# A change to a kernel

A Trainium2 kernel in raw Bass. Each change is traced through the code before it is run; then its result is given, and at the end why.

## The inputs

From the reference program:

~~~python
D_MODEL = 1024
BATCH = 1
SEQ = 512
DEPTH = 1
HEAD_DIM = 64
A_Q_HEADS = 6
A_KV_HEADS = 2
A_GROUPS = A_Q_HEADS // A_KV_HEADS
B_Q_HEADS = 6
B_KV_HEADS = 2
B_GROUPS = B_Q_HEADS // B_KV_HEADS
M_HEADS = 4
N_MEM = 256
GRID_W = 64
Q_BLOCK = 128
WINDOW = 128
ROPE_THETA = 10000.0
N_BRANCHES = 3
N_EXPERTS = 32
TOP_K = 4
D_EXPERT = D_MODEL
SWIGLU_ALPHA = 1.702
SWIGLU_LIMIT = 7.0
MOE_BLOCK = 128
EPS = 1e-6
A_Q = A_Q_HEADS * HEAD_DIM
A_KV = A_KV_HEADS * HEAD_DIM
B_Q = B_Q_HEADS * HEAD_DIM
B_KV = B_KV_HEADS * HEAD_DIM
M_Q = M_HEADS * HEAD_DIM
GATE_W = N_BRANCHES * D_MODEL
IN_WIDTH = A_Q + 2 * A_KV + B_Q + 2 * B_KV + M_Q + GATE_W
kernel_name = "hybrid_gated_gqa_window_memory_moe_encoder"
_drawn_inputs = setup_inputs
def setup_inputs(seed: int = 0) -> dict:
    key = jax.random.key(seed)
    ks = jax.random.split(key, 24)
    f32 = jnp.float32
    w = lambda k, shape, fan_in: jax.random.normal(k, shape, f32) * fan_in ** -0.5
    gain = lambda k, shape: 1.0 + 0.02 * jax.random.normal(k, shape, f32)
    small = lambda k, shape, sc: sc * jax.random.normal(k, shape, f32)
    L = DEPTH
    return {
        "x": jax.random.normal(ks[0], (BATCH, SEQ, D_MODEL), f32),
        "mem": jax.random.normal(ks[1], (BATCH, N_MEM, D_MODEL), f32),
        "norm_mix": gain(ks[2], (L, D_MODEL)),
        "w_in": w(ks[3], (L, D_MODEL, IN_WIDTH), D_MODEL),
        "q_norm_a": gain(ks[4], (L, HEAD_DIM)),
        "k_norm_a": gain(ks[5], (L, HEAD_DIM)),
        "sink_b": small(ks[6], (L, B_Q_HEADS), 0.5),
        "norm_mem": gain(ks[7], (L, D_MODEL)),
        "w_mem_kv": w(ks[8], (L, D_MODEL, 2 * M_Q), D_MODEL),
        "w_branch_a": w(ks[9], (L, A_Q, D_MODEL), A_Q),
        "w_branch_b": w(ks[10], (L, B_Q, D_MODEL), B_Q),
        "w_branch_m": w(ks[11], (L, M_Q, D_MODEL), M_Q),
        "w_out": w(ks[12], (L, D_MODEL, D_MODEL), D_MODEL),
        "norm_ffn": gain(ks[13], (L, D_MODEL)),
        "w_router": w(ks[14], (L, D_MODEL, N_EXPERTS), D_MODEL),
        "b_router": small(ks[15], (L, N_EXPERTS), 0.01),
        "w_gate_up": w(ks[16], (L, N_EXPERTS, D_MODEL, 2 * D_EXPERT), D_MODEL),
        "b_gate_up": small(ks[17], (L, N_EXPERTS, 2 * D_EXPERT), 0.02),
        "w_down": w(ks[18], (L, N_EXPERTS, D_EXPERT, D_MODEL), D_EXPERT),
        "b_down": small(ks[19], (L, N_EXPERTS, D_MODEL), 0.02),
        "norm_final": gain(ks[20], (D_MODEL,)),
    }
def setup_inputs(seed=0):
    import zlib
    import numpy as np
    out = dict(_drawn_inputs(seed))
    spreads = {}
    factors = {'norm_mix': 3.018,
     'q_norm_a': 6.422,
     'k_norm_a': 7.023,
     'sink_b': 61.576,
     'norm_mem': 5.471,
     'b_gate_up': 18.361,
     'b_down': 21.312,
     'norm_final': 8.678,
     'norm_ffn': 4.428,
     'b_router': 6.634}
    for name, (base, spread) in spreads.items():
        noise = np.random.default_rng([zlib.crc32(name.encode()), seed]).standard_normal(out[name].shape)
        drawn = base * np.exp(spread * noise) if base else spread * noise
        out[name] = __import__('jax').numpy.asarray(drawn.astype(out[name].dtype))
    for name, factor in factors.items():
        out[name] = (out[name] * factor).astype(out[name].dtype)
    return out
~~~

## The kernel

This version passes the check below. Parts that the changes do not touch are left out, as marked.

~~~python
from contextlib import ExitStack
import numpy as np
import concourse.bass as bass
from concourse import mybir
ALU = mybir.AluOpType
ACT = mybir.ActivationFunctionType
AX_X = mybir.AxisListType.X
F32 = mybir.dt.float32
F32R = mybir.dt.float32r
BF16 = mybir.dt.bfloat16
I32 = mybir.dt.int32
U32 = mybir.dt.uint32
P = 128
D = 1024
SEQ = 512
TB = SEQ // P
KD = D // P
N_MEM = 256
MB = N_MEM // P
HD = 64
N_Q = 6
GROUPS = 3
M_HEADS = 4
GRID_W = 64
EPS = 1e-6
SCALE = HD ** -0.5
MASKED = -1e30
N_EXP = 32
# ... lines 29 to 33 left out
NJ = MAX_JOBS + MAX_JOBS % 2 + 1
QA, KA, VA = 0, 384, 512
QB, KB, VB = 640, 1024, 1152
QM, GATES = 1280, 1536
COLS = 512
# ... lines 39 to 41 left out
def constants():
# ... lines 43 to 54 left out
    cols = np.zeros((P, 8), np.float32)
# ... lines 56 to 61 left out
    before = (p[:, None] < p[None, :]).astype(np.float32)
    counter = np.broadcast_to(p[None, :].astype(np.float32), (P, P))
    mask_prev = np.where(p[None, :] >= p[:, None], 0.0, MASKED)
    mask_next = np.where(p[None, :] <= p[:, None], 0.0, MASKED)
    fixed = np.concatenate([np.eye(P), counter, cols, before, mask_prev, mask_next], 1)
    return np.ascontiguousarray(fixed.astype(np.float32)), np.ascontiguousarray(rope.astype(np.float32))
class Tally:
    def __init__(self, eng, sem, start=0):
        self.eng, self.sem, self.n = eng, sem, start
# ... lines 71 to 73 left out
    def link(self, ins):
        self.inc(ins)
        self.eng.wait_ge(self.sem, self.n)
def encoder_kernel(nc, x, mem, norm_mix, w_in, q_norm_a, k_norm_a, sink_b, norm_mem, w_mem_kv,
# ... lines 78 to 80 left out
    with ctx:
        KIB = 1024
        base = -(-nc.sbuf_base // 32) * 32
        ctx.enter_context(nc.sbuf_tensor("whole_sbuf", [P, (nc.sbuf_usable_end - base - 64) // 4], F32))
        def sb(name, shape, dt, at):
            return nc.alloc_sbuf_tensor_at(name, shape, dt, offset=base + at)
        def sem(name):
            return ctx.enter_context(nc.semaphore(name))
        wh = [sb(f"w_high{i}", [P, UNIT], F32R, at) for i, at in enumerate((0, 16 * KIB, 128 * KIB))]
        wl = [sb(f"w_low{i}", [P, UNIT], F32R, at) for i, at in enumerate((32 * KIB, 48 * KIB, 144 * KIB))]
# ... lines 91 to 98 stand in the diff
        y_hi = sb("y_hi", [P, KD, SEQ], F32R, 96 * KIB)
        y_lo = sb("y_lo", [P, KD, SEQ], F32R, 112 * KIB)
        h_hi = sb("h_hi", [P, KD, SEQ], F32R, 128 * KIB)
        h_lo = sb("h_lo", [P, KD, SEQ], F32R, 144 * KIB)
        mem_hi = sb("mem_hi", [P, KD, N_MEM], F32R, 160 * KIB)
        mem_lo = sb("mem_lo", [P, KD, N_MEM], F32R, 168 * KIB)
        y_t = sb("y_t", [P, KD, SEQ], F32, 160 * KIB)
        kv_mem = sb("kv_mem", [P, MB, COLS], F32, 166 * KIB)
        merged = sb("merged", [P, TB, D], F32, 160 * KIB)
# ... lines 108 to 119 left out
        gate_sb = sb("gate_sb", [P, TB, COLS], F32, 176 * KIB)
        gated = sb("gated", [P, 2, COLS], F32, 184 * KIB)
        x2 = sb("x2", [P, TB, D], F32, 176 * KIB)
        ffn_gain = sb("ffn_gain", [P, D], F32, 192 * KIB)
        at = 198 * KIB
        def small(name, shape, dt):
            nonlocal at
            t = sb(name, shape, dt, at)
            size = int(np.prod(shape[1:])) * (2 if dt == BF16 else 4)
# ... lines 129 to 134 stand in the diff
        row_ms = small("row_ms", [P, 8], F32)
        row_rt = small("row_rt", [P, 8], F32)
        row_rstd = small("row_rstd", [P, 8], F32)
# ... lines 138 to 147 left out
        ident = sb("ident", [P, P], F32, 206 * KIB)
        counter = sb("counter", [P, P], F32, 206 * KIB + 512)
        cols = sb("cols", [P, 8], F32, 206 * KIB + 1024)
# ... lines 151 to 156 left out
        before = small("before", [P, P], F32)
# ... lines 158 to 209 left out
        ps = ctx.enter_context(nc.psum_tensor("ps", [P, 8, 512], F32))
        h2_rows = nc.dram_tensor("h2_rows", (SEQ + SLOTS, D), F32).ap()
        x_rows = nc.dram_tensor("x_rows", (SEQ + SLOTS, D), F32).ap()
        x_in = [sem(f"x_in{t}") for t in range(TB)]
        mem_in = sem("mem_in")
        const_in = sem("const_in")
        gains_in = sem("gains_in")
        rope_in = sem("rope_in")
        rope_b_in = sem("rope_b_in")
# ... lines 219 to 224 stand in the diff
        ones_ready = sem("ones_ready")
        pool_chain = sem("pool_chain")
        dve_chain = sem("dve_chain")
# ... lines 228 to 234 stand in the diff
        wh_done = sem("wh_done")
        wl_done = sem("wl_done")
        wl_pool = sem("wl_pool")
        gemm_ps = sem("gemm_ps")
        proj_done = sem("proj_done")
# ... lines 240 to 256 left out
        gate_done = sem("gate_done")
        gated_done = sem("gated_done")
        merge_done = sem("merge_done")
        mt_ps = sem("mt_ps")
        m_hi_done = sem("m_hi_done")
        m_lo_done = sem("m_lo_done")
# ... lines 263 to 312 left out
        w_in_k = w_in[0].rearrange("(k p) n -> p k n", p=P)
        w_kv_k = w_mem_kv[0].rearrange("(k p) n -> p k n", p=P)
# ... lines 315 to 335 stand in the diff
                return [(r, w_out_k[:, :, (u - 16) * COLS:(u - 15) * COLS])]
            half, branch = (u - 4) // 2 // 3, (u - 4) // 2 % 3
            if u % 2 == 0:
                c = GATES + branch * D + half * COLS
                return [(r, w_in_k[:, :, c:c + COLS])]
            n = slice(half * COLS, (half + 1) * COLS)
# ... lines 342 to 346 left out
        BANK = [0 if u == 3 else 4 * (u % 2) for u in range(18)]
# ... lines 348 to 350 left out
        for n in UNIT_TB:
            GEMMS.append(GEMMS[-1] + n)
        RAW_BASE, loads = [], [0, 0]
        for u in range(UNITS):
            loads[u % 2] += 16 * len(unit_parts(u))
            RAW_BASE.append(loads[u % 2])
        def halves(u):
# ... lines 358 to 371 stand in the diff
        HEADS = [("a", GROUPS * g + j, g, j) for g in range(2) for j in range(GROUPS)]
        HEADS += [("m", m // 2 + GROUPS * (m % 2), m % 2, 6 + m // 2) for m in range(M_HEADS)]
        HEADS += [("b", GROUPS * g + j, g, GROUPS + j) for g in range(2) for j in range(GROUPS)]
        NH = len(HEADS)
        FIRST = {n: "amb".index(HEADS[n][0]) for n in range(NH) if n == 0 or HEADS[n][0] != HEADS[n - 1][0]}
        FIRST_B = M_HEADS + N_Q
        WIDTH = {"m": N_MEM, "a": SEQ, "b": 3 * P}
        PAIRS = (GROUPS, M_HEADS // 2, GROUPS)
# ... lines 380 to 382 left out
        def window(qb):
            lo, hi = max(qb - 1, 0), min(qb + 2, TB)
# ... lines 385 to 406 left out
        def wait_low(eng, i, m):
            for parts, done, start in ((POOL_PARTS, wl_pool, 0), (DVE_PARTS, wl_done, W1)):
                if m % PARTS in parts:
                    eng.wait_ge(done, i * (2 * len(parts)) + (start + m // PARTS * len(parts) + parts.index(m % PARTS) + 1))
# ... lines 411 to 413 left out
        block = ctx.enter_context(nc.Block())
        @block.sync
# ... lines 416 to 430 stand in the diff
            sp.dma_start(rope_sb[:].rearrange("p a t d -> p (a t d)"), rope[:, 0:W_ROPE // 2]).then_inc(rope_in, 16)
            for h in range(8):
                gain = q_norm_a if h < N_Q else k_norm_a
                sp.dma_start(head_gain[:, h, :], gain.to_broadcast([P, HD])).then_inc(rope_in, 16)
            sp.dma_start(sinks[:], sink_b.to_broadcast([P, N_Q])).then_inc(rope_in, 16)
            for u in range(2, UNITS):
                load_unit(u)
                if u == 5:
                    sp.wait_ge(gemm_ps, GEMMS[4])
                    sp.dma_start(rope_b[:].rearrange("p a t d -> p (a t d)"), rope[:, W_ROPE // 2:]).then_inc(rope_b_in, 16)
            sp.wait_ge(y_ps, NH)
            sp.dma_start(ffn_gain[:], norm_ffn.to_broadcast([P, D])).then_inc(router_in, 16)
            sp.wait_ge(gemm_ps, GEMMS[16])
            sp.dma_start(router_w[:], w_router[0].rearrange("(k p) e -> p k e", p=P)).then_inc(router_in, 16)
            sp.dma_start(router_b[:], b_router[0].rearrange("(e a) -> e a", a=1)).then_inc(router_in, 16)
            sp.dma_start(before[:], fixed[:, 2 * P + 8:3 * P + 8]).then_inc(router_in, 16)
# ... lines 447 to 482 left out
            sp.dma_start(final_gain[:], norm_final.rearrange("(a n) -> a n", a=1).to_broadcast([P, D])).then_inc(fgain_in, 16)
            for t in range(TB):
                sp.wait_ge(out_ready, t + 1)
                sp.dma_start(out[0, t * P:(t + 1) * P, :], xf[:, t, :]).then_inc(out_done, 16)
# ... lines 487 to 529 stand in the diff
                for j in range(PAIRS[b]):
                    act.wait_ge(qk_ps, PREP_BANKS[b] + j + 1)
                    nc.scalar.activation(q_t[0:HD, j, :], ps[0:HD, 4 + j, :], ACT.Copy).then_inc(qk_low, 1)
                act.wait_ge(qk_ps, PREP_BANKS[b + 1])
                nc.scalar.activation(k_t[:], ps[:, 4 + PAIRS[b], :], ACT.Copy).then_inc(qk_low, 1)
            def exps(n):
                kind = HEADS[n][0]
                w = WIDTH[kind]
                for half in range(2):
                    act.wait_ge(max_ready, 2 * n + half + 1)
                    for qb in range(2 * half, 2 * half + 2):
                        if n:
                            act.wait_ge(pt_ps, TB * (n - 1) + qb + 1)
                        nc.scalar.activation(probs[:, qb, 0:w], ps[:, qb, 0:w], ACT.Exp, bias=neg_max[:, n % 2, qb:qb + 1],
                                             scale=SCALE, accum_out=row_sum[:, n % 2, qb:qb + 1]).then_inc(exp_done, 1)
# ... lines 545 to 548 left out
            def take_probs_t(n):
# ... lines 550 to 552 left out
                for qb in range(TB):
                    act.wait_ge(pt_ps, TB * n + qb + 1)
                    lo, hi = window(qb)[:2] if kind == "b" else (0, WIDTH[kind] // P)
                    nc.scalar.activation(probs_t[:, lo:hi, qb * P:(qb + 1) * P],
                                         ps[:, 4 + qb % 2, 0:(hi - lo) * P].rearrange("p (c q) -> p c q", q=P),
                                         ACT.Copy).then_inc(pt_done, 1)
            def take_y(n):
                half, chunk = HEADS[n][2:]
                act.wait_ge(y_ps, n + 1)
                nc.scalar.activation(y_t[HD * half:HD * (half + 1), chunk, :], ps[HD * half:HD * (half + 1), 6 + n % 2, :],
                                     ACT.Copy).then_inc(y_done, 1)
# ... lines 564 to 570 stand in the diff
                if n + 1 in FIRST:
                    take_y(n)
                    act.wait_ge(score_ps, TB * (n + 1))
# ... lines 574 to 576 left out
                    exps(n + 1)
                    take_y(n)
                else:
# ... lines 580 to 597 stand in the diff
                    act.wait_ge(sq2_done, t)
                nc.scalar.activation(ps[:, 2:4, :], x2[:, t, :].rearrange("p (a n) -> p a n", a=2), ACT.Square,
                                     accum_out=row_ss[:, t:t + 1]).then_inc(sq2_done, 1)
                act.wait_ge(ms2_ready, t + 1)
                nc.scalar.activation(row_rt[:, t:t + 1], row_ms[:, t:t + 1], ACT.Sqrt).then_inc(rt2_ready, 1)
            for t in range(TB):
# ... lines 604 to 606 left out
                nc.scalar.activation(h2_t[:, 0:4, :], ps[:, 0, :].rearrange("p (k m) -> p k m", k=4),
                                     ACT.Copy).then_inc(h2t_a, 1)
            for t in range(TB):
                act.wait_ge(top_ready, t + 1)
                nc.scalar.activation(top_e[:, t, :], top_v[:, t, 0:TOP_K], ACT.Exp, bias=top_neg[:, t:t + 1],
                                     accum_out=top_sum[:, t:t + 1]).then_inc(top_exp, 1)
# ... lines 613 to 628 left out
            with act.Fori(0, n_pairs) as i:
                for b in range(2):
# ... lines 631 to 647 left out
                    for n in range(2):
                        nc.scalar.activation(y_sb[:, n * COLS:(n + 1) * COLS], ps[:, 4 + n, :], ACT.Copy,
                                             scale=slot_gate[:, b:b + 1]).then_inc(y_ready, 1)
# ... lines 651 to 657 left out
        def _(pool):
# ... lines 659 to 699 left out
            with pool.Fori(0, n_pairs) as i:
                for b in range(2):
# ... lines 702 to 712 left out
                    nc.gpsimd.indirect_dma_start(out=x_rows, out_offset=bass.IndirectOffsetOnAxis(ap=slot_row[:, b:b + 1], axis=0),
                                                 in_=y_sb[:], in_offset=None, compute_op=ALU.add).then_inc(added, 16)
            pool.wait_ge(added, n_pairs * 32 + 16)
            for s in range(2):
                pool.wait_ge(xg_in[s], n_pairs * 16 + 16 * (1 - s))
# ... lines 718 to 754 stand in the diff
                step.inc(nc.vector.tensor_tensor(heads[t], heads[t],
                                                 head_ss[:, 8 * t:8 * t + 8].rearrange("p (h a) -> p h a", a=1).to_broadcast([P, 8, HD]), ALU.mult))
            dve.wait_ge(dve_chain, step.n)
            for t in range(TB):
                step.inc(nc.vector.tensor_tensor(heads[t], heads[t], head_gain[:], ALU.mult))
# ... lines 760 to 796 left out
            def normalise(n, half):
# ... lines 798 to 805 left out
                for qb in range(2 * half, 2 * half + 2):
                    p = probs[:, qb, 0:WIDTH[kind]]
                    nc.vector.tensor_scalar(p, p, row_inv[:, n % 2, qb:qb + 1], None, ALU.mult).then_inc(probs_ready, 1)
            dve.wait_ge(q_zero, 1)
            for n in range(NH):
# ... lines 811 to 818 left out
                if n < TB:
                    dve.wait_ge(proj_done, 3 * TB)
                    if n == 0:
                        dve.wait_ge(rope_b_in, 16)
                    rotate(n, QB, rope_b, rope_b_cos, rope_b_sin, 1)
# ... lines 824 to 832 stand in the diff
                    m = merged[:, t, half * COLS:(half + 1) * COLS]
                    if branch == 0:
                        nc.vector.tensor_tensor(m, ps[:, 4 + t, :], gate_sb[:, t, :], ALU.mult).then_inc(gated_done, 1)
                        continue
                    adds = TB * (2 * half + branch - 1) + t
                    if adds:
                        dve.wait_ge(merge_done, adds)
# ... lines 840 to 849 stand in the diff
                    dve.wait_ge(gemm_ps, GEMMS[16 + n] + t + 1)
                    v = x2[:, t, n * COLS:(n + 1) * COLS]
                    nc.vector.tensor_tensor(v, v, ps[:, 4 * n + t, :], ALU.add).then_inc(x2_done, 1)
# ... lines 853 to 855 left out
                    nc.vector.tensor_scalar(row_ms[:, t:t + 1], row_ss[:, t:t + 1], 1.0 / D, EPS, ALU.mult, ALU.add).then_inc(ms2_ready, 1)
# ... lines 857 to 860 left out
                    nc.vector.scalar_tensor_tensor(out=h2[:, t, :], in0=x2[:, t, :], scalar=row_rstd[:, t:t + 1], in1=ffn_gain[:],
                                                   op0=ALU.mult, op1=ALU.mult).then_inc(h2_done, 1)
            for t in range(TB):
# ... lines 864 to 868 left out
                nc.vector.tensor_scalar(logits_t[:, t, :], ps[0:N_EXP, 4 + t, 0:P], router_b[:, 0:1], None, ALU.add).then_inc(lt_sb, 1)
                dve.wait_ge(lg_ps, t + 1)
                step.link(nc.vector.tensor_copy(logits[:, t, :], ps[:, 4 + t, P:P + N_EXP]))
                step.link(nc.vector.max(top_v[:, t, :], logits[:, t, :]))
                step.inc(nc.vector.max_index(top_i[:, t, :], top_v[:, t, :], logits[:, t, :]))
                nc.vector.tensor_scalar(top_neg[:, t:t + 1], top_v[:, t, 0:1], -1.0, None, ALU.mult).then_inc(top_ready, 1)
# ... lines 875 to 880 stand in the diff
                                                 top_if[:, t:t + 1, 0:TOP_K].to_broadcast([P, N_EXP, TOP_K]), ALU.is_equal))
            dve.wait_ge(dve_chain, step.n)
            step.link(nc.vector.tensor_reduce(chosen[:].rearrange("p t e -> p (t e)"), one_hot[:].rearrange("p t e k -> p (t e) k"), AX_X, ALU.add))
            for t in range(TB):
                ins = nc.vector.tensor_tensor(chosen_sum[:, t + 1, :], chosen_sum[:, t, :], chosen[:, t, :], ALU.add)
                if t == TB - 1:
                    ins.then_inc(chosen_ready, 1)
# ... lines 888 to 1006 left out
            for t in range(TB):
                dve.wait_ge(fsq_done, t + 1)
                nc.vector.tensor_scalar(f_ms[:, t:t + 1], f_ss[:, t:t + 1], 1.0 / D, EPS, ALU.mult, ALU.add).then_inc(fms_ready, 1)
                dve.wait_ge(frt_ready, t + 1)
                step.link(nc.vector.reciprocal(f_rstd[:, t:t + 1], f_rt[:, t:t + 1]))
                nc.vector.scalar_tensor_tensor(out=xf[:, t, :], in0=xf[:, t, :], scalar=f_rstd[:, t:t + 1], in1=final_gain[:],
                                               op0=ALU.mult, op1=ALU.mult).then_inc(out_ready, 1)
        @block.tensor
        def _(pe):
            def three(bank, hi, lo, w_hi, w_lo, start, stop):
# ... lines 1017 to 1047 stand in the diff
                if k % 2:
                    last.then_inc(tr_ps, 1)
            gemm(1, h_hi, h_lo, lambda t: pe.wait_ge(h_lo_done, KD + t + 1))
            gemm(2, h_hi, h_lo, lambda t: pe.wait_ge(proj_done, t + 1))
            def prepare(n):
                b = FIRST[n]
                if n == 0:
                    pe.wait_ge(proj_done, 2 * TB)
# ... lines 1056 to 1061 left out
                for j in range(PAIRS[b]):
                    for t in range(TB):
                        last = turn(4 + j, t * P, proj[:, t, q0 + j * P:q0 + (j + 1) * P])
                    last.then_inc(qk_ps, 1)
                for c in range(4):
                    src = kv_mem[:, c % 2, (c // 2) * P:(c // 2 + 1) * P] if k0 is None else proj[:, c, k0:k0 + P]
                    last = turn(4 + PAIRS[b], c * P, src)
                last.then_inc(qk_ps, 1)
            def scores(n, qb):
# ... lines 1071 to 1082 left out
                if kind == "b":
                    lo, hi, off = window(qb)
# ... lines 1085 to 1088 left out
                    last = nc.tensor.matmul(ps[:, qb, 2 * P:3 * P], ident_b[:], band[:, 1 if qb < TB - 1 else 2, :],
                                            start=False, stop=True, skip_group_check=True)
                else:
                    keys = k_t[:, (chunk - 6) * N_MEM:(chunk - 5) * N_MEM] if kind == "m" else k_t[:]
                    last = nc.tensor.matmul(ps[:, qb, 0:WIDTH[kind]], q_b, keys, start=True, stop=True)
                last.then_inc(score_ps, 1)
            def turn_probs(n, qb):
# ... lines 1096 to 1099 left out
                lo, hi, off = window(qb) if kind == "b" else (0, WIDTH[kind] // P, 0)
                for c in range(hi - lo):
                    last = turn(4 + qb % 2, c * P, probs[:, qb, (off + c) * P:(off + c + 1) * P])
                last.then_inc(pt_ps, 1)
            def times_v(n):
# ... lines 1105 to 1112 left out
                for qb in range(TB):
                    pe.wait_ge(pt_done, TB * n + qb + 1)
                    lo, hi = window(qb)[:2] if kind == "b" else (0, len(v))
                    for c in range(lo, hi):
                        last = nc.tensor.matmul(ps[:, 6 + n % 2, qb * P:(qb + 1) * P], v[c], probs_t[:, c, qb * P:(qb + 1) * P],
                                                start=c == lo, stop=c == hi - 1)
                last.then_inc(y_ps, 1)
            prepare(0)
            gemm(3, mem_hi, mem_lo, lambda t: pe.wait_ge(proj_done, 2 * TB + t + 1))
            for qb in range(TB):
                scores(0, qb)
            for n in range(NH):
# ... lines 1125 to 1127 left out
                    turn_probs(n, qb)
                times_v(n)
                if n + 1 in FIRST:
# ... lines 1131 to 1136 stand in the diff
                        pe.wait_ge(exp_done, TB * NH)
                    else:
                        pe.wait_ge(gate_done, TB * (i - 1) + t + 1)
                def branch_bank(t):
                    if i == 0:
                        pe.wait_ge(y_lo_done, 1)
# ... lines 1143 to 1161 stand in the diff
                    pe.wait_ge(h2t_a, t)
                    pe.wait_ge(h2t_d, t)
                for k in range(KD):
                    last = turn(k // 4, (k % 4) * P, h2[:, t, k * P:(k + 1) * P])
                last.then_inc(h2t_ps, 1)
                pe.wait_ge(h2t_a, t + 1)
                pe.wait_ge(h2t_d, t + 1)
                for k in range(KD):
                    last = nc.tensor.matmul(ps[0:N_EXP, 4 + t, 0:P], router_w[:, k, :], h2_t[:, k, :], start=k == 0, stop=k == KD - 1)
                last.then_inc(lt_ps, 1)
                pe.wait_ge(lt_sb, t + 1)
                turn(4 + t, P, logits_t[:, t, :]).then_inc(lg_ps, 1)
# ... lines 1174 to 1184 left out
            for t in range(TB):
                last = turn(4, t * P, route_gate[:, t, :])
# ... lines 1187 to 1190 left out
            for t in range(TB):
                nc.tensor.matmul(ps[:, 5, t * 64:t * 64 + NJ], place_t[:, t, :], job_hot[0:N_EXP, :], start=True, stop=True)
                last = nc.tensor.matmul(ps[:, 6, t * 64:t * 64 + NJ], gate_t[:, t, :], job_hot[0:N_EXP, :], start=True, stop=True)
            last.then_inc(jobs_ps, 1)
            def slots(n):
                pe.wait_ge(slot_hot_ready, n + 1)
                for t in range(TB):
                    last = nc.tensor.matmul(ps[:, 7, 0:4], slot_hot[:, t, :], slot_rhs[:, t, :], start=t == 0, stop=t == TB - 1)
                last.then_inc(slot_ps, 1)
            def turn_tokens(s, h):
                for k in range(4):
                    last = turn(7 - h, k * P, xg[s][:, (4 * h + k) * P:(4 * h + k + 1) * P])
# ... lines 1203 to 1260 left out
def kernel(**inputs):
# ... lines 1262 to 1264 left out
    fixed, rope = constants()
    arrays, args = {}, []
    for name, a in [(n, inputs[n]) for n in _INS] + [("fixed", fixed), ("rope", rope)]:
        a = np.ascontiguousarray(a)
        arrays[f"in_{name}"] = a
        args.append(nc.dram_tensor(f"in_{name}", a.shape, mybir.dt.from_np(a.dtype), kind="ExternalInput").ap())
# ... lines 1271 to 1274 left out
~~~

## The check

Each version is built for the chip and then run in the instruction-level simulator with its race detector on. The run must end, and the outputs must be finite and agree with the reference within bounds. A version can fail by a data race, a semaphore race, a deadlock, NaN or inf, wrong values, a read of memory that it has not written, or a refusal by the build. The simulator fills memory that was never written with NaN and refuses most reads of bytes that still belong to an earlier tile.

## Change 1, to the kernel above

~~~diff
--- before.py
+++ after.py
@@ -91,8 +91,8 @@
         raw = [sb(f"w_raw{i}", [P, UNIT], F32, (64 + 16 * i) * KIB) for i in range(4)]
         x_sb = sb("x_sb", [P, TB, D], F32, 96 * KIB)
         mem_sb = sb("mem_sb", [P, MB, D], F32, 112 * KIB)
-        mix_gain = sb("mix_gain", [P, D], F32, 120 * KIB)
-        mem_gain = sb("mem_gain", [P, D], F32, 124 * KIB)
+        x_squares = sb("x_squares", [P, TB, D], F32, 160 * KIB)
+        mem_squares = sb("mem_squares", [P, MB, D], F32, 120 * KIB)
         proj = sb("proj", [P, TB, GATES], F32, 96 * KIB)
         squares = sb("squares", [P, TB, COLS], F32, 120 * KIB)
         probs = sb("probs", [P, TB, COLS], F32, 120 * KIB)
@@ -129,6 +129,8 @@
             at += -(-size // 32) * 32
             return t
         band = small("band", [P, 3, P], BF16)
+        gain_rows = small("gain_rows", [2 * KD, P], F32)
+        gains = small("gains", [P, 2 * KD], F32)
         sinks = small("sinks", [P, N_Q], F32)
         sinks8 = small("sinks8", [P, N_Q, TB], F32)
         row_ss = small("row_ss", [P, 8], F32)
@@ -219,6 +221,7 @@
         band_in = sem("band_in")
         bias_in = sem("bias_in")
         raw_in = [sem(f"raw_in{i}") for i in range(2)]
+        first_in = sem("first_in")
         part_in = [sem(f"part_in{i}") for i in range(8)]
         x2_in = sem("x2_in")
         router_in = sem("router_in")
@@ -228,7 +231,9 @@
         sq_done = sem("sq_done")
         ms_ready = sem("ms_ready")
         rt_ready = sem("rt_ready")
-        xs_ready = sem("xs_ready")
+        tr_ps_gain = sem("tr_ps_gain")
+        gains_ready = sem("gains_ready")
+        rstd_ready = sem("rstd_ready")
         tr_ps = sem("tr_ps")
         h_hi_done = sem("h_hi_done")
         h_lo_done = sem("h_lo_done")
@@ -315,21 +320,10 @@
         w_out_k = w_out[0].rearrange("(k p) n -> p k n", p=P)
         def kview(t, k, n):
             return t[:, 0:k * n].rearrange("p (k n) -> p k n", k=k)
-        def heads_split(dst, src, nk):
-            parts = []
-            for g in range(2):
-                for j in range(GROUPS):
-                    parts.append((dst[:, :, (2 * j + g) * HD:(2 * j + g + 1) * HD],
-                                  src[:, :, (GROUPS * g + j) * HD:(GROUPS * g + j + 1) * HD]))
-            return parts
         def unit_parts(u):
             r = kview(raw[u % 2], KD, COLS)
-            if u == 0:
-                return heads_split(r[:, :, 0:384], w_in_k[:, :, QA:KA], KD) + [(r[:, :, 384:512], w_in_k[:, :, KA:VA])]
-            if u == 1:
-                return [(r[:, :, 0:128], w_in_k[:, :, VA:QB])] + heads_split(r[:, :, 128:512], w_in_k[:, :, QB:KB], KD)
-            if u == 2:
-                return [(r, w_in_k[:, :, KB:GATES])]
+            if u < 3:
+                return [(r, w_in_k[:, :, u * COLS:(u + 1) * COLS])]
             if u == 3:
                 return [(r, w_kv_k)]
             if u >= 16:
@@ -358,14 +352,15 @@
             mid = (UNIT_K[u] + 1) // 2
             return ((0, mid), (mid, UNIT_K[u]))
         def split_high(act, u):
-            act.wait_ge(raw_in[u % 2], RAW_BASE[u])
             if u >= 2:
                 act.wait_ge(gemm_ps, GEMMS[u - 1])
             for a, b in halves(u):
+                act.wait_ge(*((first_in, 16) if u == a == 0 else (raw_in[u % 2], RAW_BASE[u])))
                 nc.scalar.activation(wh[u % 2][:, a * COLS:b * COLS], raw[u % 2][:, a * COLS:b * COLS],
                                      ACT.Copy).then_inc(wh_done, 1)
-        def split_low(dve, u):
-            for n, (a, b) in enumerate(halves(u)):
+        def split_low(dve, u, parts=(0, 1)):
+            for n in parts:
+                a, b = halves(u)[n]
                 dve.wait_ge(wh_done, 2 * u + n + 1)
                 nc.vector.tensor_tensor(wl[u % 2][:, a * COLS:b * COLS], raw[u % 2][:, a * COLS:b * COLS],
                                         wh[u % 2][:, a * COLS:b * COLS].bitcast(F32), ALU.subtract).then_inc(wl_done, 1)
@@ -416,15 +411,14 @@
         def _(sp):
             for t in range(TB):
                 sp.dma_start(x_sb[:, t, :], x[0, t * P:(t + 1) * P, :]).then_inc(x_in[t], 16)
-            sp.dma_start(ident[:], fixed[:, 0:P]).then_inc(const_in, 16)
-            sp.dma_start(counter[:], fixed[:, P:2 * P]).then_inc(const_in, 16)
-            sp.dma_start(cols[:], fixed[:, 2 * P:2 * P + 8]).then_inc(const_in, 16)
             def load_unit(u):
                 if u >= 2:
                     sp.wait_ge(wl_done, 2 * (u - 1))
                 for dst, src in unit_parts(u):
                     sp.dma_start(dst, src).then_inc(raw_in[u % 2], 16)
-            load_unit(0)
+            mid = KD // 2
+            sp.dma_start(kview(raw[0], KD, COLS)[:, 0:mid, :], w_in_k[:, 0:mid, 0:COLS]).then_inc(first_in, 16)
+            sp.dma_start(kview(raw[0], KD, COLS)[:, mid:, :], w_in_k[:, mid:, 0:COLS]).then_inc(raw_in[0], 16)
             load_unit(1)
             for t in range(MB):
                 sp.dma_start(mem_sb[:, t, :], mem[0, t * P:(t + 1) * P, :]).then_inc(mem_in, 16)
@@ -487,43 +481,51 @@
             sp.wait_ge(out_done, 16 * TB)
         @block.scalar
         def _(act):
-            act.dma_start(mix_gain[:], norm_mix.to_broadcast([P, D])).then_inc(gains_in, 16)
-            act.dma_start(mem_gain[:], norm_mem.to_broadcast([P, D])).then_inc(gains_in, 16)
-            for t in range(TB):
-                act.wait_ge(x_in[t], 16)
-                nc.scalar.activation(ps[:, 2 * t:2 * t + 2, :], x_sb[:, t, :].rearrange("p (a n) -> p a n", a=2), ACT.Square,
-                                     accum_out=row_ss[:, t:t + 1]).then_inc(sq_done, 1)
-            act.wait_ge(ms_ready, 1)
-            nc.scalar.activation(row_rt[:, 0:4], row_ms[:, 0:4], ACT.Sqrt).then_inc(rt_ready, 1)
+            act.dma_start(gain_rows[0:KD, :], norm_mix[0].rearrange("(k p) -> k p", p=P)).then_inc(gains_in, 16)
+            act.dma_start(gain_rows[KD:2 * KD, :], norm_mem[0].rearrange("(k p) -> k p", p=P)).then_inc(gains_in, 16)
+            act.dma_start(ident[:], fixed[:, 0:P]).then_inc(gains_in, 16)
+            act.dma_start(counter[:], fixed[:, P:2 * P]).then_inc(const_in, 16)
+            act.dma_start(cols[:], fixed[:, 2 * P:2 * P + 8]).then_inc(const_in, 16)
             for k in range(KD):
                 act.wait_ge(tr_ps, k + 1)
-                nc.scalar.activation(h_hi[:, k, :], ps[:, k % 4, :], ACT.Copy).then_inc(h_hi_done, 1)
+                nc.scalar.activation(h_hi[:, k, :], ps[:, k, :], ACT.Identity, scale=gains[:, k:k + 1]).then_inc(h_hi_done, 1)
             split_high(act, 0)
+            for t in range(TB):
+                act.wait_ge(x_in[t], 16)
+                nc.scalar.activation(x_squares[:, t, :], x_sb[:, t, :], ACT.Square, accum_out=row_ss[:, t:t + 1]).then_inc(sq_done, 1)
             split_high(act, 1)
             act.wait_ge(mem_in, 16 * MB)
             for t in range(MB):
-                act.wait_ge(sq_done, TB)
-                nc.scalar.activation(ps[:, 4 + 2 * t:6 + 2 * t, :], mem_sb[:, t, :].rearrange("p (a n) -> p a n", a=2),
-                                     ACT.Square, accum_out=row_ss[:, 4 + t:5 + t]).then_inc(sq_done, 1)
-            act.wait_ge(ms_ready, 2)
-            nc.scalar.activation(row_rt[:, 4:6], row_ms[:, 4:6], ACT.Sqrt).then_inc(rt_ready, 1)
-            def take_proj(u, dst):
+                nc.scalar.activation(mem_squares[:, t, :], mem_sb[:, t, :], ACT.Square,
+                                     accum_out=row_ss[:, 4 + t:5 + t]).then_inc(sq_done, 1)
+            act.wait_ge(ms_ready, 1)
+            nc.scalar.activation(row_rt[:, 0:6], row_ms[:, 0:6], ACT.Sqrt).then_inc(rt_ready, 1)
+            act.wait_ge(rstd_ready, 1)
+            def take_proj(u, pieces, row=0):
                 for t in range(UNIT_TB[u]):
                     if u == 0 and t == 2:
                         act.wait_ge(tr_ps, KD + 4)
                     act.wait_ge(gemm_ps, GEMMS[u] + t + 1)
-                    nc.scalar.activation(dst(t), ps[:, BANK[u] + t, :], ACT.Copy).then_inc(proj_done, 1)
-            take_proj(0, lambda t: proj[:, t, 0:COLS])
+                    for dst, a, b in pieces(t):
+                        src, n = ps[:, BANK[u] + t, a:b], b - a
+                        if n == N_Q * HD:
+                            dst = dst.rearrange("p (j g d) -> p g j d", g=2, d=HD)
+                            src = src.rearrange("p (g j d) -> p g j d", g=2, d=HD)
+                        ins = nc.scalar.activation(dst, src, ACT.Copy, scale=row_rstd[:, row + t:row + t + 1])
+                    ins.then_inc(proj_done, 1)
+            take_proj(0, lambda t: [(proj[:, t, QA:KA], 0, 384), (proj[:, t, KA:VA], 384, 512)])
             for q in range(KD // 2):
                 act.wait_ge(tr_ps, KD + q + 1)
-                nc.scalar.activation(mem_hi[:, 2 * q:2 * q + 2, :], ps[:, 4 + q, :].rearrange("p (k m) -> p k m", k=2),
-                                     ACT.Copy).then_inc(h_hi_done, 1)
+                for k in (2 * q, 2 * q + 1):
+                    ins = nc.scalar.activation(mem_hi[:, k, :], ps[:, 4 + q, (k % 2) * N_MEM:(k % 2 + 1) * N_MEM], ACT.Identity,
+                                               scale=gains[:, KD + k:KD + k + 1])
+                ins.then_inc(h_hi_done, 1)
             split_high(act, 2)
-            act.wait_ge(ms_ready, 3)
+            act.wait_ge(ms_ready, 2)
             nc.scalar.activation(head_rt[:], head_ss[:], ACT.Sqrt).then_inc(rt_ready, 1)
-            take_proj(1, lambda t: proj[:, t, COLS:2 * COLS])
+            take_proj(1, lambda t: [(proj[:, t, VA:QB], 0, 128), (proj[:, t, QB:KB], 128, 512)])
             split_high(act, 3)
-            take_proj(2, lambda t: proj[:, t, 2 * COLS:3 * COLS])
+            take_proj(2, lambda t: [(proj[:, t, 2 * COLS:3 * COLS], 0, COLS)])
             split_high(act, 4)
             split_high(act, 5)
             def prepare(b):
@@ -564,7 +566,7 @@
             act.wait_ge(q_zero, 1)
             prepare(0)
             act.wait_ge(gemm_ps, GEMMS[4])
-            take_proj(3, lambda t: kv_mem[:, t, :])
+            take_proj(3, lambda t: [(kv_mem[:, t, :], 0, COLS)], row=TB)
             exps(0)
             for n in range(NH):
                 take_probs_t(n)
@@ -580,18 +582,22 @@
                     take_y(n)
             act.wait_ge(y_done, NH)
             nc.scalar.activation(y_hi[:], y_t[:], ACT.Copy).then_inc(y_hi_done, 1)
+            def take_merged(ks):
+                for k in ks:
+                    act.wait_ge(mt_ps, k + 1)
+                    nc.scalar.activation(h_hi[:, k, :], ps[:, k, :], ACT.Copy).then_inc(m_hi_done, 1)
             for i in range(6):
                 g = 4 + 2 * i
                 for t in range(TB):
                     act.wait_ge(gemm_ps, GEMMS[g] + t + 1)
                     if i:
                         act.wait_ge(gated_done, TB * (i - 1) + t + 1)
-                    nc.scalar.activation(gate_sb[:, t, :], ps[:, t, :], ACT.Sigmoid).then_inc(gate_done, 1)
+                    nc.scalar.activation(gate_sb[:, t, :], ps[:, t, :], ACT.Sigmoid, scale=row_rstd[:, t:t + 1]).then_inc(gate_done, 1)
+                if i == 5:
+                    take_merged(range(KD // 2))
                 split_high(act, g + 2)
                 split_high(act, g + 3)
-            for k in range(KD):
-                act.wait_ge(mt_ps, k + 1)
-                nc.scalar.activation(h_hi[:, k, :], ps[:, k, :], ACT.Copy).then_inc(m_hi_done, 1)
+            take_merged(range(KD // 2, KD))
             for t in range(TB):
                 act.wait_ge(x2_done, TB + t + 1)
                 if t:
@@ -718,37 +724,33 @@
         @block.vector
         def _(dve):
             step = Tally(dve, dve_chain)
-            dve.wait_ge(sq_done, TB)
-            nc.vector.tensor_scalar(row_ms[:, 0:4], row_ss[:, 0:4], 1.0 / D, EPS, ALU.mult, ALU.add).then_inc(ms_ready, 1)
-            dve.wait_ge(rt_ready, 1)
-            step.link(nc.vector.reciprocal(row_rstd[:, 0:4], row_rt[:, 0:4]))
-            dve.wait_ge(gains_in, 32)
-            for t in range(TB):
-                nc.vector.scalar_tensor_tensor(out=x_sb[:, t, :], in0=x_sb[:, t, :], scalar=row_rstd[:, t:t + 1], in1=mix_gain[:],
-                                               op0=ALU.mult, op1=ALU.mult).then_inc(xs_ready, 1)
+            dve.wait_ge(tr_ps_gain, 1)
+            nc.vector.tensor_copy(gains[:], ps[:, 0, 0:2 * KD]).then_inc(gains_ready, 1)
+            dve.wait_ge(gains_ready, 1)
             for k in range(KD):
                 dve.wait_ge(h_hi_done, k + 1)
-                nc.vector.tensor_tensor(h_lo[:, k, :], ps[:, k % 4, :], h_hi[:, k, :].bitcast(F32), ALU.subtract).then_inc(h_lo_done, 1)
+                nc.vector.scalar_tensor_tensor(out=h_lo[:, k, :], in0=ps[:, k, :], scalar=gains[:, k:k + 1],
+                                               in1=h_hi[:, k, :].bitcast(F32), op0=ALU.mult, op1=ALU.subtract).then_inc(h_lo_done, 1)
             split_low(dve, 0)
             split_low(dve, 1)
             dve.wait_ge(sq_done, TB + MB)
-            nc.vector.tensor_scalar(row_ms[:, 4:6], row_ss[:, 4:6], 1.0 / D, EPS, ALU.mult, ALU.add).then_inc(ms_ready, 1)
-            dve.wait_ge(rt_ready, 2)
-            step.link(nc.vector.reciprocal(row_rstd[:, 4:6], row_rt[:, 4:6]))
-            for t in range(MB):
-                nc.vector.scalar_tensor_tensor(out=mem_sb[:, t, :], in0=mem_sb[:, t, :], scalar=row_rstd[:, 4 + t:5 + t], in1=mem_gain[:],
-                                               op0=ALU.mult, op1=ALU.mult).then_inc(xs_ready, 1)
+            nc.vector.tensor_scalar(row_ms[:, 0:6], row_ss[:, 0:6], 1.0 / D, EPS, ALU.mult, ALU.add).then_inc(ms_ready, 1)
+            dve.wait_ge(rt_ready, 1)
+            nc.vector.reciprocal(row_rstd[:, 0:6], row_rt[:, 0:6]).then_inc(rstd_ready, 1)
             for q in range(KD // 2):
                 dve.wait_ge(h_hi_done, KD + q + 1)
-                nc.vector.tensor_tensor(mem_lo[:, 2 * q:2 * q + 2, :], ps[:, 4 + q, :].rearrange("p (k m) -> p k m", k=2),
-                                        mem_hi[:, 2 * q:2 * q + 2, :].bitcast(F32), ALU.subtract).then_inc(h_lo_done, 1)
+                for k in (2 * q, 2 * q + 1):
+                    ins = nc.vector.scalar_tensor_tensor(out=mem_lo[:, k, :], in0=ps[:, 4 + q, (k % 2) * N_MEM:(k % 2 + 1) * N_MEM],
+                                                         scalar=gains[:, KD + k:KD + k + 1], in1=mem_hi[:, k, :].bitcast(F32),
+                                                         op0=ALU.mult, op1=ALU.subtract)
+                ins.then_inc(h_lo_done, 1)
             split_low(dve, 2)
             dve.wait_ge(rope_in, 16 * 10)
             dve.wait_ge(proj_done, TB)
             step.link(nc.vector.tensor_tensor(squares[:], proj[:, :, 0:COLS], proj[:, :, 0:COLS], ALU.mult))
             step.link(nc.vector.tensor_reduce(head_ss[:], squares[:].rearrange("p t (h d) -> p (t h) d", d=HD), AX_X, ALU.add))
             nc.vector.tensor_scalar(head_ss[:], head_ss[:], 1.0 / HD, EPS, ALU.mult, ALU.add).then_inc(ms_ready, 1)
-            dve.wait_ge(rt_ready, 3)
+            dve.wait_ge(rt_ready, 2)
             step.link(nc.vector.reciprocal(head_ss[:], head_rt[:]))
             heads = [proj[:, t, 0:COLS].rearrange("p (h d) -> p h d", d=HD) for t in range(TB)]
             for t in range(TB):
@@ -824,9 +826,17 @@
             dve.wait_ge(y_hi_done, 1)
             nc.vector.tensor_tensor(y_lo[:], y_t[:], y_hi[:].bitcast(F32), ALU.subtract).then_inc(y_lo_done, 1)
             dve.wait_ge(y_lo_done, 1)
+            def take_merged(ks):
+                for k in ks:
+                    dve.wait_ge(m_hi_done, k + 1)
+                    nc.vector.tensor_tensor(h_lo[:, k, :], ps[:, k, :], h_hi[:, k, :].bitcast(F32), ALU.subtract).then_inc(m_lo_done, 1)
             for i in range(6):
                 half, branch = i // 3, i % 3
-                split_low(dve, 6 + 2 * i)
+                if i == 5:
+                    take_merged(range(KD // 2))
+                    split_low(dve, 16, (0,))
+                else:
+                    split_low(dve, 6 + 2 * i)
                 for t in range(TB):
                     dve.wait_ge(gemm_ps, GEMMS[5 + 2 * i] + t + 1)
                     dve.wait_ge(gate_done, TB * i + t + 1)
@@ -840,10 +850,10 @@
                     nc.vector.tensor_tensor(gated[:, t % 2, :], ps[:, 4 + t, :], gate_sb[:, t, :], ALU.mult).then_inc(gated_done, 1)
                     dve.wait_ge(gated_done, TB * i + t + 1)
                     nc.vector.tensor_tensor(m, m, gated[:, t % 2, :], ALU.add).then_inc(merge_done, 1)
+                if i == 5:
+                    split_low(dve, 16, (1,))
                 split_low(dve, 7 + 2 * i)
-            for k in range(KD):
-                dve.wait_ge(m_hi_done, k + 1)
-                nc.vector.tensor_tensor(h_lo[:, k, :], ps[:, k, :], h_hi[:, k, :].bitcast(F32), ALU.subtract).then_inc(m_lo_done, 1)
+            take_merged(range(KD // 2, KD))
             dve.wait_ge(x2_in, 16 * TB)
             for n in range(2):
                 for t in range(TB):
@@ -875,6 +885,7 @@
             dve.wait_ge(dve_chain, step.n)
             step.link(nc.vector.tensor_copy(top_if[:], top_i[:]))
             step.inc(nc.vector.memset(chosen_sum[:, 0, :], 0.0))
+            dve.wait_ge(const_in, 32)
             experts = counter[:, 0:N_EXP].rearrange("p (e k) -> p e k", k=1).to_broadcast([P, N_EXP, TOP_K])
             for t in range(TB):
                 step.inc(nc.vector.tensor_tensor(one_hot[:, t, :, :], experts,
@@ -1017,31 +1028,34 @@
                 nc.tensor.matmul(bank, hi, w_hi, start=start, stop=False)
                 nc.tensor.matmul(bank, hi, w_lo, start=False, stop=False)
                 return nc.tensor.matmul(bank, lo, w_hi, start=False, stop=stop)
-            def gemm(u, hi, lo, free):
+            def gemm(u, hi, lo, free, ks=None):
                 n_k = UNIT_K[u]
+                ks = ks or range(n_k)
                 mid = halves(u)[0][1]
                 h_w, l_w = kview(wh[u % 2], n_k, COLS), kview(wl[u % 2], n_k, COLS)
                 for t in range(UNIT_TB[u]):
                     free(t)
-                    for k in range(n_k):
+                    for k in ks:
                         if t == 0 and k in (0, mid):
                             pe.wait_ge(wl_done, 2 * u + (2 if k else 1))
                         m = slice(t * P, (t + 1) * P)
                         last = three(ps[:, BANK[u] + t, :], hi[:, k, m], lo[:, k, m], h_w[:, k, :], l_w[:, k, :], k == 0, k == n_k - 1)
-                    last.then_inc(gemm_ps, 1)
+                    if ks[-1] == n_k - 1:
+                        last.then_inc(gemm_ps, 1)
             def turn(bank, col, src):
                 n = src.shape[0]
                 return nc.tensor.transpose(ps[0:src.shape[1], bank, col:col + n], src, ident[0:n, 0:n])
-            pe.wait_ge(const_in, 48)
-            pe.wait_ge(xs_ready, TB)
-            for k in range(KD):
-                if k >= 4:
-                    pe.wait_ge(h_lo_done, k - 3)
-                for t in range(TB):
-                    last = turn(k % 4, t * P, x_sb[:, t, k * P:(k + 1) * P])
-                last.then_inc(tr_ps, 1)
+            pe.wait_ge(gains_in, 48)
+            turn(0, 0, gain_rows[:]).then_inc(tr_ps_gain, 1)
+            pe.wait_ge(gains_ready, 1)
+            for t in range(TB):
+                pe.wait_ge(x_in[t], 16)
+                for k in range(KD):
+                    last = turn(k, t * P, x_sb[:, t, k * P:(k + 1) * P])
+                    if t == TB - 1:
+                        last.then_inc(tr_ps, 1)
             gemm(0, h_hi, h_lo, lambda t: pe.wait_ge(h_lo_done, KD))
-            pe.wait_ge(xs_ready, TB + MB)
+            pe.wait_ge(mem_in, 16 * MB)
             for k in range(KD):
                 for t in range(MB):
                     last = turn(4 + k // 2, (k % 2) * N_MEM + t * P, mem_sb[:, t, k * P:(k + 1) * P])
@@ -1131,6 +1145,14 @@
                     prepare(n + 1)
                     for qb in range(TB):
                         scores(n + 1, qb)
+            def turn_merged(ks, free):
+                if ks[0]:
+                    pe.wait_ge(merge_done, 4 * TB)
+                for k in ks:
+                    free(k)
+                    for t in range(TB):
+                        last = turn(k, t * P, merged[:, t, k * P:(k + 1) * P])
+                    last.then_inc(mt_ps, 1)
             for i in range(6):
                 def gate_bank(t):
                     if i == 0:
@@ -1143,19 +1165,16 @@
                     else:
                         pe.wait_ge(gated_done, TB * (i - 1) + t + 1)
                 gemm(4 + 2 * i, h_hi, h_lo, gate_bank)
+                if i == 5:
+                    pe.wait_ge(merge_done, 2 * TB)
+                    turn_merged(range(KD // 2), lambda k: pe.wait_ge(gate_done, 5 * TB + k + 1))
                 k0 = (0, 3, 6)[i % 3]
                 gemm(5 + 2 * i, y_hi[:, k0:, :], y_lo[:, k0:, :], branch_bank)
-            for k in range(KD):
-                if k == 0:
-                    pe.wait_ge(merge_done, 2 * TB)
-                    pe.wait_ge(gate_done, 6 * TB)
-                if k == 4:
-                    pe.wait_ge(merge_done, 4 * TB)
-                for t in range(TB):
-                    last = turn(k, t * P, merged[:, t, k * P:(k + 1) * P])
-                last.then_inc(mt_ps, 1)
-            for u in (16, 17):
-                gemm(u, h_hi, h_lo, lambda t: pe.wait_ge(m_lo_done, KD))
+            mid = KD // 2
+            gemm(16, h_hi, h_lo, lambda t: pe.wait_ge(m_lo_done, mid), range(mid))
+            turn_merged(range(mid, KD), lambda k: None)
+            gemm(16, h_hi, h_lo, lambda t: pe.wait_ge(m_lo_done, KD), range(mid, KD))
+            gemm(17, h_hi, h_lo, lambda t: None)
             for t in range(TB):
                 pe.wait_ge(h2_done, t + 1)
                 if t:
~~~

### Trace

**Step 1. The hunks in order.**
- Buffers: `mix_gain` and `mem_gain` go. `x_squares` takes 160–176 KiB and `mem_squares` 120–128 KiB. `gain_rows` (512 B) and `gains` (64 B) join the small area.
- Semaphores: `first_in`, `tr_ps_gain`, `gains_ready`, `rstd_ready` come and `xs_ready` goes.
- `unit_parts`: units 0–2 become one natural-order load each. `split_high` waits per half, and `split_low` takes a list of halves.
- Sync queue: three constants leave it, and unit 0 loads as two halves.
- ACT: five DMAs, gain-scaled `h_hi`, squares in SBUF, one Sqrt over six columns, row-scaled `take_proj` with head reordering, scaled Sigmoid, `take_merged` in two parts.
- DVE: gains copy, fused `h_lo`, one rstd pass, split `take_merged`, a `const_in` wait.
- PE: a gain transpose, raw x transposes over banks 0–7, `gemm` with `ks`, `turn_merged`, unit 16 in two parts.

**Step 2. Do the new SBUF ranges collide?** `x_squares` covers `mem_hi` (160–168) and `mem_lo` (168–176). ACT writes the squares with `sq_done`; DVE waits `sq_done, TB + MB` = 6, raises `ms_ready`, then `rstd_ready`; ACT waits for both before `mem_hi`. DVE writes `mem_lo` only after `h_hi_done` ≥ 9. `mem_squares` is next covered by `squares`, which DVE writes after `proj_done` ≥ 4, later than the same chain. Both are ordered.

**Step 3. May `proj` overwrite x and mem too early?** A `proj` row is 6 KiB, so unit 0 writes 96–98, 102–104, 108–110 and 114–116 KiB. The last lies in `mem_sb` (112–120). PE's reads of x end before gemm 0 raises `gemm_ps`. Its mem reads are covered by `act.wait_ge(tr_ps, KD + 4)` at t == 2. ACT's own Square reads are covered by the `rstd_ready` chain. DVE no longer touches `x_sb`. Closed.

**Step 4. The gains.** The two `gain_rows` DMAs and `ident` give `gains_in` 48, the full sum PE waits for. `turn(0, 0, gain_rows[:])` has a [16, 128] source, `ident[0:16, 0:16]`, and output `ps[0:128, 0, 0:16]`. DVE copies all 16 columns after `tr_ps_gain`, and PE waits `gains_ready` before x overwrites bank 0. ACT reads `gains` only after `tr_ps`, which follows that wait, and DVE waits `gains_ready` itself. Column k holds norm_mix and column 8+k holds norm_mem, matching the scale slices.

**Step 5. The x transposes.** For t = 0 each k writes bank k, columns 0–127; at t = 3 bank k is complete and `tr_ps` becomes k+1. ACT takes bank 0 at 1 and bank 7 at 8; DVE follows on `h_hi_done`. The old four-bank reuse wait is not needed with eight banks. gemm 0 and the mem turns into banks 4–7 come after `h_lo_done` 8. gemm 1 enters bank 4+t at `h_lo_done` 8+t+1, after DVE read that mem bank. No bank is shared by two engines unordered.

**Step 6. Mem halves carry only one increment per pair.** The first of two ACT writes has no semaphore. The Trainium skill's page on TensorE calls the ACT and DVE queues strict FIFO; the increment rides on the second instruction. Is the first then complete? The two write disjoint columns through one in-order pipe, so the later completion covers the earlier. The same shape appears in `take_proj`. This is the weakest ordering, though no reordering is stated for these engines.

**Step 7. Unit 0 counts.** `unit_parts(0)` has one entry, so `RAW_BASE[0]` = 16. The second half alone raises `raw_in[0]` to 16 and the first raises `first_in`. `u == a == 0` picks `first_in` for half (0, 4) only. Unit 2 reloads raw[0] after `wl_done` ≥ 2, so unit 0 is finished and `raw_in[0]` goes to 32.

**Step 8. The head order.** Columns 512–1023 are VA (128) then QB (384); columns 0–511 are QA (384) then KA. Source head 3g+j goes to destination 2j+g through `(g j d)` and `(j g d)`, as the removed `heads_split` did. Only 384-wide pieces are reordered. Each side has three free dims. A [P, 1] scale with Copy is legal; the printed `y_sb` line also uses one.

**Step 9. The arithmetic.** Tokens sit on partitions in `proj`, `kv_mem` and the gate banks, so `row_rstd[:, t]` is the right scalar; mem uses `row=TB`, columns 4 and 5. Columns 0–5 of `row_ss` are written before `row_ms[:, 0:6]`. A row scale commutes with the matmul. `h_lo` is x·g − `h_hi`, with one PSUM tensor input. `ms_ready` and `rt_ready` now count 1 for rows, 2 for heads, on both sides.

**Step 10. Turning the first half of merged.** In i = 5 PE runs gemm 14, waits `merge_done` 8 (half 0, two adding branches of four), and turns k = 0..3 after `gate_done` 20+k+1, so the Sigmoid has left bank k. ACT writes `h_hi` after all four gemm 14 increments, the last previous reader. DVE writes `h_lo` after `m_hi_done`. Then gemm 15 uses banks 4–7.

**Step 11. Is there a cycle?** DVE's `take_merged` needs ACT's, which needs `gated_done` 20 from i = 4. `split_low(16, (0,))` needs `wh_done` 33; ACT gets there after `GEMMS[15]`, meaning gemm 14 is done, and the load needs `wl_done` 30, reached in i = 4. gemm 15 needs `wl_done` 32, also from i = 4. gemm 16 part one needs `m_lo_done` 4 and `wl_done` 33, both before DVE's t loop. Turns 4–7 need `merge_done` 16, from that loop. ACT's unit 17 needs gemm 15 only. Part two needs `wl_done` 34 and `m_lo_done` 8. No cycle.

**Step 12. Does unit 16's partial sum survive?** Banks 0–3 start at k == 0 in part one. The turns between go to banks 4–7, so their clearing of bits, which the Trainium skill's PSUM page confines to one bank, misses them. Part two adds with start False, and `gemm_ps` rises only when `ks[-1]` is 7. gemm 17 reuses banks 4–7 after `m_lo_done` 8, already waited for.

**Step 13. Constants.** `const_in` now totals 32, and DVE waits 32 before the printed use of `counter`. Uses of `cols`, any other wait on `const_in`, the maker of `ident_b`, and the small area's full sum are left out. Growth is 576 B; the total cannot be formed.

**Step 14. Forecast.** No printed line leads to a failure. The riskiest new access is unit 16's accumulation held open across the turns of k = 4..7, closed by `turn(k, ...)` going to banks 4–7 and by `pe.wait_ge(m_lo_done, KD)`. Remaining doubt lies in the unseen users of constants and small space. The version should pass.

Verdict before the run: it passes the check (chance of passing: 82 in 100).

### Result

The version passed the check.

## Why change 1 passed

A near version failed with a data race:

~~~text
RaceCondition: Single-core race (core 0)
READ(counter_110) without proper synchronization with prior op WRITE(counter_110) that updates const_in to 16, but this READ only waited on const_in >= 0. The prior op is SDMA packets on HWDGE queue of Activation (qActDynamicHW) engines 0,1,2,3,4,5,6,7,8,9,10,11,12,13,14,15 (#3 on engine 0).
Prior Instruction I-646 : ACT DMACopy out=[dt.float32@counter_110_set:[[128, 128], [1, 128]]] in=[dt.float32@in_fixed_set+128:[[648, 128], [1, 128]]] queue=qActDynamicHW mode=Copy oob_is_err=True cce_op=AluOpType.bypass single_packet=False ant_dge_precooked=True  update:S[const_in]+=16
[cut]
~~~

From that version to this one:

~~~diff
--- before.py
+++ after.py
@@ -886,4 +886,5 @@
             step.link(nc.vector.tensor_copy(top_if[:], top_i[:]))
             step.inc(nc.vector.memset(chosen_sum[:, 0, :], 0.0))
+            dve.wait_ge(const_in, 32)
             experts = counter[:, 0:N_EXP].rearrange("p (e k) -> p e k", k=1).to_broadcast([P, N_EXP, TOP_K])
             for t in range(TB):
~~~

The place where it could most easily have broken is the read of `counter`. The change moves its load to the ACT queue, counted on `const_in` together with `cols`. It also replaces `pe.wait_ge(const_in, 48)`, which stood ahead of the first transposes, with `pe.wait_ge(gains_in, 48)`. In the kernel before the change that older PE wait came before all the work from which DVE's routing input follows, so it covered DVE's read of `counter` indirectly. After the change, apart from the DVE wait described next, nothing printed that leads to that read waits on `const_in`.

`dve.wait_ge(const_in, 32)`, placed before `experts = counter[:, 0:N_EXP]...` is used, restores the order. The near version lacks exactly that line. Its message names the write I-646, which brings `const_in` to 16, and a read of `counter` that "only waited on const_in >= 0". The printed part of the message, which is cut, does not show the reader; the `ALU.is_equal` instruction that takes `experts` is the likely one.

The value 32 is the full sum of two DMAs. By the Trainium skill's DMA page only a full count shows that data has landed, and increments of DMAs sharing a semaphore can mix. The deciding rule comes from the message: a read of DMA-written bytes needs proper synchronization that shows that DMA complete, here a wait on its semaphore `const_in`, even when the load was issued long before. Harm on a chip from the near version is not run.

The trace in hindsight. Step 13 decided it: it names the 32 total and DVE's wait before the printed use of `counter`, though step 14 ranks unit 16's open accumulation as the greater risk.

Step 11 is false in one phrase, "ACT's unit 17 needs gemm 15 only". `split_high` also waits `raw_in[1]`, whose load waits `wl_done` 32. That count is reached in i = 4, so there is still no cycle.

The other counts hold on recount: `merge_done` 8 and 16, `wh_done` 33, `wl_done` 30, 33 and 34, and 576 B of growth.

Step 13 left open unseen users of `cols` and `const_in`, the maker of `ident_b` and the small area's total. The pass settles these for the build and the simulator.

To carry over. When a change moves a constant's load to another queue or semaphore and replaces an early wait that covered it, list every later reader of that constant and find for each a wait on the full count of the semaphore that now covers the load.
